# A change to a kernel

A Trainium2 kernel in Tile for eight cores. Each change is traced through the code before it is run; then its result is given, and at the end why.

## The inputs

From the reference program:

~~~python
D_MODEL = 1024
BATCH = 1
SEQ = 1024
DEPTH = 2
N_MIXERS = 4
GROUP_W = D_MODEL // N_MIXERS
CONV_K = 31
S5_CH = 16
S5_GROUPS = GROUP_W // S5_CH
S5_STATE = 64
SHORT_K = 3
DA_HEADS = 4
DA_VDIM = GROUP_W // DA_HEADS
DA_QKDIM = DA_VDIM // 2
ROT_DIM = DA_QKDIM // 4
ROPE_THETA = 500000.0
Q_BLOCK = 128
FFN_HIDDEN = -(-8 * D_MODEL // (3 * 256)) * 256
IN_CONF = 2 * GROUP_W
IN_S5 = GROUP_W
IN_SC = 3 * GROUP_W
IN_DA = 3 * GROUP_W
OFF_S5 = IN_CONF
OFF_SC = OFF_S5 + IN_S5
OFF_DA = OFF_SC + IN_SC
IN_TOTAL = OFF_DA + IN_DA
DEEPNORM_ALPHA = (2.0 * DEPTH) ** 0.25
DEEPNORM_BETA = (8.0 * DEPTH) ** -0.25
LN_EPS = 1e-5
kernel_name = "hybrid_parallel_mixer_encoder"
~~~

The reference program's inputs, by name, type and shape, before any split over the cores:

~~~text
x: bfloat16 [1, 1024, 1024]
w_in: bfloat16 [2, 1024, 2304]
w_out: bfloat16 [2, 1024, 1024]
conf_dw_w: bfloat16 [2, 31, 256]
conf_dw_b: bfloat16 [2, 256]
conf_ln_g: bfloat16 [2, 256]
conf_ln_b: bfloat16 [2, 256]
s5_a_re: bfloat16 [2, 2, 16, 64]
s5_a_im: bfloat16 [2, 2, 16, 64]
s5_log_step: bfloat16 [2, 2, 16]
s5_b_re: bfloat16 [2, 2, 16, 64, 16]
s5_b_im: bfloat16 [2, 2, 16, 64, 16]
s5_c_re: bfloat16 [2, 2, 16, 16, 64]
s5_c_im: bfloat16 [2, 2, 16, 16, 64]
s5_d: bfloat16 [2, 256]
s5_w_glu: bfloat16 [2, 256, 256]
s5_b_glu: bfloat16 [2, 256]
sc_conv_w: bfloat16 [2, 3, 256]
da_lq1: bfloat16 [2, 32]
da_lk1: bfloat16 [2, 32]
da_lq2: bfloat16 [2, 32]
da_lk2: bfloat16 [2, 32]
da_subln_g: bfloat16 [2, 64]
ln1_g: bfloat16 [2, 1024]
ln1_b: bfloat16 [2, 1024]
w_ffn1: bfloat16 [2, 1024, 2816]
w_ffn3: bfloat16 [2, 1024, 2816]
w_ffn2: bfloat16 [2, 2816, 1024]
ln2_g: bfloat16 [2, 1024]
ln2_b: bfloat16 [2, 1024]
~~~

## The kernel

This version passes the check below.

~~~python
import math
import ml_dtypes
import numpy as np
import concourse.bass as bass
from concourse import mybir
A = mybir.AluOpType
F = mybir.ActivationFunctionType
X = mybir.AxisListType.X
BF = mybir.dt.bfloat16
F32 = mybir.dt.float32
DEPTH = 2
ALPHA = (2.0 * DEPTH) ** 0.25
EPS = 1e-5
GROUPS = [list(range(8))]
FCH = [(0, 512), (512, 512), (1024, 512), (1536, 512), (2048, 512), (2560, 256)]
C_ID, C_AL, C_PM, C_ON, C_EB, C_J31, C_J3, C_MK, C_END = 0, 128, 256, 384, 512, 752, 799, 830, 846
def input_shard_spec():
    return {}
def _const_table():
    t = np.zeros((128, C_END), np.float32)
    t[:, C_ID:C_ID + 128] = np.eye(128)
    t[:, C_AL:C_AL + 128] = ALPHA * np.eye(128)
    for b in range(4):
        for d in range(4):
            t[b * 32 + d, C_PM + b * 32 + d + 4] = 1.0
            t[b * 32 + d + 4, C_PM + b * 32 + d] = 1.0
    t[:, C_ON:C_ON + 128] = 1.0 / 256.0
    for q in range(16):
        t[q, C_EB + 7 * 16 + q] = 1.0
    for x in range(8, 39):
        t[38 - x, C_J31 + x] = 0.5
    for x in range(14, 17):
        t[16 - x, C_J3 + x] = 1.0
    for p in range(128):
        t[p, C_MK + p % 16] = 1.0
    return t.astype(ml_dtypes.bfloat16)
def _rope_table():
    tab = np.zeros((8, 128, 256), np.float32)
    inv = 500000.0 ** (-np.arange(0, 8, 2, dtype=np.float32) / 8.0)
    for r in range(8):
        pos = 8.0 * np.arange(128) + r
        tab[r, :, 0:128] = 1.0
        for b in range(4):
            for d in range(4):
                ang = (pos * inv[d]).astype(np.float32).astype(np.float64)
                tab[r, b * 32 + d, 0:128] = np.cos(ang)
                tab[r, b * 32 + d + 4, 0:128] = np.cos(ang)
                tab[r, b * 32 + d, 128:256] = -np.sin(ang)
                tab[r, b * 32 + d + 4, 128:256] = np.sin(ang)
    return tab
def kernel(tc, ins, outs):
    nc = tc.nc
    pid = nc.partition_id()
    cst_d = nc.inline_tensor(_const_table(), name="cst_tab")
    rope_d = nc.inline_tensor(_rope_table(), name="rope_tab")
    with (
        tc.sbuf_pool(name="one", bufs=1) as sb,
        tc.sbuf_pool(name="two", bufs=2) as sb2,
        tc.sbuf_pool(name="ring", bufs=3) as ring,
        tc.psum_pool(name="psb", bufs=2) as psb,
        tc.psum_pool(name="pso", bufs=2) as pso,
        tc.psum_pool(name="psa", bufs=2) as psa,
    ):
        _body(tc, nc, ins, outs, pid, cst_d, rope_d, sb, sb2, ring, psb, pso, psa)
def _body(tc, nc, ins, outs, pid, cst_d, rope_d, sb, sb2, ring, psb, pso, psa):
    V, S, G = nc.vector, nc.scalar, nc.gpsimd
    class PE:
        pin = False
        def matmul(self, *a, **k):
            r = nc.tensor.matmul(*a, **k)
            return tc.keep_in_program_order(r) if self.pin else r
        def transpose(self, *a, **k):
            r = nc.tensor.transpose(*a, **k)
            return tc.keep_in_program_order(r) if self.pin else r
    T = PE()
    def bank(shape, dt=F32):
        return psb.tile(shape, dt, name="bank", tag="bank")
    def bank2(shape, dt=F32):
        return psb.tile(shape, dt, name="st", tag="st")
    wq = []
    def wdma(out, in_):
        d = nc.sync.dma_start(out=out, in_=in_)
        if len(wq) >= 2:
            tc.add_manual_dep(
                d.ins, wq[-2].ins.name,
                mybir.DependencyInfo(mybir.DependencyClass.Sync, mybir.DependencyReason.DATA),
                reason="pace",
            )
        wq.append(d)
    cst = sb.tile([128, C_END], BF, name="cst")
    S.dma_start(out=cst[:], in_=cst_d[:, :])
    xr = sb.tile([128, 1024], BF, name="xr", tag="xh")
    nc.sync.dma_start(
        out=xr[:],
        in_=ins["x"][0].rearrange("(c r) d -> r c d", r=8)[bass.ds(pid, 1)].rearrange("o c d -> (o c) d"),
    )
    ident = cst[:, C_ID:C_ID + 128]
    alphaI = cst[:, C_AL:C_AL + 128]
    perm = cst[:, C_PM:C_PM + 128]
    ones256 = cst[:, C_ON:C_ON + 128]
    mask16 = cst[:, C_MK:C_MK + 16]
    def ebig(j):
        return cst[0:16, C_EB + (7 - j) * 16:C_EB + (7 - j) * 16 + 128]
    def load_wi(l):
        wi = sb.tile([128, 8, 2304], BF, name="wi", tag="wi")
        src = ins["w_in"][l].rearrange("(k p) e -> p k e", p=128)
        for c0, c1 in ((1792, 2048), (1536, 1792), (2048, 2304), (0, 256), (256, 512), (512, 768),
                       (768, 1024), (1024, 1280), (1280, 1536)):
            wdma(wi[:, :, c0:c1], src[:, :, c0:c1])
        return wi
    def load_wo(l):
        wg = sb.tile([128, 2, 256], BF, name="wg", tag="wg")
        wdma(wg[:], ins["s5_w_glu"][l].rearrange("(t p) e -> p t e", p=128))
        wo = sb.tile([128, 6, 1024], BF, name="wo", tag="wo")
        src = ins["w_out"][l, 0:768].rearrange("(t p) e -> p t e", p=128)
        for t in (0, 2, 4):
            wdma(wo[:, t:t + 2, :], src[:, t:t + 2, :])
        wod = sb.tile([64, 4, 1024], BF, name="wod", tag="wod")
        wdma(wod[:], ins["w_out"][l, 768:1024].rearrange("(h e) d -> e h d", h=4))
        return wg, wo, wod
    def load_chunk(l, f):
        o, w = FCH[f]
        w1 = ring.tile([128, 8, 512], BF, name="w1", tag="w1")
        w3 = ring.tile([128, 8, 512], BF, name="w3", tag="w3")
        w2 = ring.tile([128, 4, 1024], BF, name="w2", tag="w2")
        s1 = ins["w_ffn1"][l].rearrange("(k p) e -> p k e", p=128)
        s3 = ins["w_ffn3"][l].rearrange("(k p) e -> p k e", p=128)
        s2 = ins["w_ffn2"][l].rearrange("(j p) e -> p j e", p=128)
        for dst, src in ((w1, s1), (w3, s3)):
            for h in range(0, 8, 4):
                wdma(dst[:, h:h + 4, 0:w], src[:, h:h + 4, o:o + w])
        n = w // 128
        for h in range(0, n, 2):
            wdma(w2[:, h:h + 2, :], s2[:, o // 128 + h:o // 128 + h + 2, :])
        return w1, w3, w2
    wi0 = load_wi(0)
    rope = sb.tile([128, 256], F32, name="rope")
    S.dma_start(out=rope[:], in_=rope_d[bass.ds(pid, 1)].rearrange("o p c -> (o p) c"))
    an = sb.tile([8, 3, 128], BF, name="an")
    for i, nm in enumerate(("s5_a_re", "s5_a_im")):
        S.dma_start(out=an[:, i, 0:64], in_=ins[nm].rearrange("l d (t g) n -> g (l d t) n", t=2)[bass.ds(pid, 1)].rearrange("o a n -> (o a) n"))
    ls = sb.tile([8, 1], BF, name="ls")
    S.dma_start(out=ls[:], in_=ins["s5_log_step"].rearrange("l d (t g) -> g (l d t)", t=2)[bass.ds(pid, 1)].rearrange("o (a u) -> (o a) u", u=1))
    cn = sb.tile([16, 2, 8, 64], BF, name="cn", tag="r2")
    bn = sb.tile([64, 2, 8, 16], BF, name="bn")
    for i, nm in enumerate(("re", "im")):
        S.dma_start(out=bn[:, i], in_=ins["s5_b_" + nm].rearrange("l d (t g) n p -> g n (l d t) p", t=2)[bass.ds(pid, 1)].rearrange("o n a p -> (o n) a p"))
        S.dma_start(out=cn[:, i],
                    in_=ins["s5_c_" + nm].rearrange("l d (t g) p n -> g p (l d t) n", t=2)[bass.ds(pid, 1)].rearrange("o p a n -> (o p) a n"))
    cw = sb.tile([31, 2, 2, 16], BF, name="cw")
    sw = sb.tile([3, 2, 2, 16], BF, name="sw")
    for l in range(DEPTH):
        G.dma_start(out=cw[:, l], in_=ins["conf_dw_w"][l].rearrange("k (t g p) -> g k t p", t=2, g=8)[bass.ds(pid, 1)].rearrange("o k t p -> (o k) t p"))
        G.dma_start(out=sw[:, l], in_=ins["sc_conv_w"][l].rearrange("k (t g p) -> g k t p", t=2, g=8)[bass.ds(pid, 1)].rearrange("o k t p -> (o k) t p"))
    lq = sb.tile([1, 4, 64], BF, name="lq")
    for i, nm in enumerate(("da_lq1", "da_lq2", "da_lk1", "da_lk2")):
        G.dma_start(out=lq[:, i, :], in_=ins[nm].rearrange("l (o d) -> o (l d)", o=1))
    sd = sb.tile([16, 4], BF, name="sd")
    G.dma_start(out=sd[:], in_=ins["s5_d"].rearrange("l (t g p) -> g p (l t)", t=2, g=8)[bass.ds(pid, 1)].rearrange("o p a -> (o p) a"))
    prow = sb.tile([128, 128], BF, name="prow")
    V.memset(prow[:], 0.0)
    for i, nm in enumerate(("ln1_g", "ln1_b", "ln2_g", "ln2_b")):
        G.dma_start(out=prow[16 * i:16 * i + 16, :], in_=ins[nm].rearrange("l (k p) -> (l k) p", p=128))
    for i, nm in enumerate(("conf_dw_b", "conf_ln_g", "conf_ln_b", "s5_b_glu")):
        G.dma_start(out=prow[64 + 4 * i:68 + 4 * i, :], in_=ins[nm].rearrange("l (k p) -> (l k) p", p=128))
    G.dma_start(out=prow[80:82, 0:64], in_=ins["da_subln_g"][:, :])
    onesf = sb.tile([128, 128], F32, name="onesf")
    V.memset(onesf[:], 1.0)
    ones1 = onesf[0:1, :]
    magic = sb.tile([128, 1], F32, name="magic")
    V.memset(magic[:], 12582912.0)
    nmagic = sb.tile([128, 1], F32, name="nmagic")
    V.memset(nmagic[:], -12582912.0)
    mhalf = sb.tile([128, 4], F32, name="mhalf")
    V.memset(mhalf[:], -0.5)
    vsrc = sb.tile([128, 8, 65], BF, name="vsrc")
    V.memset(vsrc[:], 1.0)
    qkd = sb.tile([128, 8, 192], BF, name="qkd")
    G.memset(qkd[64:128, :, :], 0.0)
    V.memset(qkd[64:65, :, :], 1.0)
    Q = [sb.tile([128, 8, 64], BF, name=f"Q{c}") for c in range(2)]
    V.memset(Q[0][:], 0.0)
    V.memset(Q[1][:], 0.0)
    mt = sb.tile([128, 8, 65], BF, name="mt")
    V.memset(mt[:], 0.0)
    yc = sb.tile([128, 4, 128], BF, name="yc")
    ys = sb.tile([128, 4, 128], BF, name="ys")
    V.memset(yc[:], 0.0)
    V.memset(ys[:], 0.0)
    cio = sb.tile([128, 128], F32, name="cio")
    V.tensor_tensor_scan(cio[:], onesf[:], onesf[:], -1.0, op0=A.mult, op1=A.add)
    def transpose8(src, gcol=None, bcol=None):
        pt = bank([128, 8, 128], BF)
        for k in range(8):
            T.transpose(pt[:, k, :], src[:, k * 128:(k + 1) * 128], ident)
        dst = sb2.tile([128, 8, 128], BF, name="xT", tag="xT")
        if gcol is None:
            V.tensor_copy(dst[:, 0:4, :], pt[:, 0:4, :])
            S.copy(dst[:, 4:8, :], pt[:, 4:8, :])
        else:
            for k in range(8):
                g, b = prt[:, gcol + k:gcol + k + 1], prt[:, bcol + k:bcol + k + 1]
                if k % 2 == 0:
                    V.tensor_scalar(dst[:, k, :], pt[:, k, :], g, b, op0=A.mult, op1=A.add)
                else:
                    S.activation(dst[:, k, :], pt[:, k, :], F.Identity, bias=b, scale=g)
        return dst
    xT = transpose8(xr)
    def prep_rows():
        ptp = bank([128, 128], BF)
        T.transpose(ptp[:], prow[:], ident)
        prt = sb.tile([128, 128], F32, name="prt")
        V.tensor_copy(prt[:], ptp[:])
        hbg = sb.tile([128, 4], F32, name="hbg")
        V.tensor_scalar(hbg[:], prt[:, 76:80], 0.5, None, op0=A.mult)
        subg = sb.tile([64, 2], F32, name="subg")
        for l in range(DEPTH):
            li = 0.8 - 0.6 * math.exp(-0.3 * l)
            V.tensor_scalar(subg[:, l:l + 1], prt[0:64, 80 + l:81 + l], 1.0 - li, None, op0=A.mult)
        return prt, hbg, subg
    def pt_(nm, shape, dt=F32):
        return sb.tile(shape, dt, name=nm, tag=nm)
    def tt(E, o, a, b, op):
        E.tensor_tensor(o, a, b, op=op)
    scratch = {}
    def new_scratch():
        scratch["c"] = sb.tile([128, 4, 288], F32, name="ctmp", tag="pT")
    def cmul(orr, oi, ar, ai, br, bi, shape, E2=None):
        sz = int(np.prod(shape[1:]))
        def tv(i):
            v = scratch["c"][:, i, 0:sz]
            if len(shape) == 3:
                return v.rearrange("p (a b) -> p a b", a=shape[1])
            if len(shape) == 4:
                return v.rearrange("p (a b c) -> p a b c", a=shape[1], b=shape[2])
            return v
        E2 = E2 or V
        tt(V, tv(0), ar, br, A.mult)
        tt(V, tv(1), ai, bi, A.mult)
        tt(E2, orr, tv(0), tv(1), A.subtract)
        tt(V, tv(2), ar, bi, A.mult)
        tt(V, tv(3), ai, br, A.mult)
        tt(E2, oi, tv(2), tv(3), A.add)
    MAGIC = 12582912.0
    def reduce_(out, k, x):
        V.tensor_scalar(k, x, 1.0 / (2 * math.pi), MAGIC, op0=A.mult, op1=A.add)
        V.tensor_scalar(k, k, MAGIC, None, op0=A.subtract)
        V.scalar_tensor_tensor(out, k, -6.28125, x, op0=A.mult, op1=A.add)
        V.scalar_tensor_tensor(out, k, -0.0019353071795864769, out, op0=A.mult, op1=A.add)
    def prep_params():
        W = 8
        new_scratch()
        V.tensor_copy(an[:, 0:2, 64:128], an[:, 0:2, 0:64])
        V.tensor_copy(an[:, 2, :], ls[:].broadcast_to([8, 128]))
        pa = bank([128, 3, W])
        for i in range(3):
            T.matmul(pa[:, i, :], lhsT=an[:, i, :], rhs=ident[0:8, 0:8], start=True, stop=True)
        ap = pt_("ap", [128, 3, W])
        V.tensor_copy(ap[:], pa[:])
        lr, lim = ap[:, 0, :], ap[:, 1, :]
        sc = pt_("sc", [128, 18, W])
        step, mag, th, kk, rr, sn, sh, cm1, cs = (sc[:, i, :] for i in range(9))
        t0, t1, t2, t3, pr, den, fr, fi, mm1 = (sc[:, i, :] for i in range(9, 18))
        def mul(o, a, b):
            tt(V, o, a, b, A.mult)
        S.activation(step, ap[:, 2, :], F.Exp)
        mul(t0, lr, step)
        S.activation(mag, t0, F.Exp)
        mul(th, lim, step)
        reduce_(rr, kk, th)
        r8 = pt_("r8", [128, W])
        V.tensor_scalar(t0, rr, 8.0, None, op0=A.mult)
        reduce_(r8[:], kk, t0)
        V.tensor_scalar(rr, rr, 3.1415925, -3.1415925, op0=A.min, op1=A.max)
        S.activation(sn, rr, F.Sin)
        S.activation(sh, rr, F.Sin, scale=0.5)
        V.scalar_tensor_tensor(cm1, sh, -2.0, sh, op0=A.mult, op1=A.mult)
        V.tensor_scalar(cs, cm1, 1.0, None, op0=A.add)
        PA = pt_("PA", [128, 2, 9, W])
        Ar, Ai = PA[:, 0], PA[:, 1]
        V.memset(Ar[:, 0, :], 1.0)
        V.memset(Ai[:, 0, :], 0.0)
        mul(Ar[:, 1, :], mag, cs)
        mul(Ai[:, 1, :], mag, sn)
        V.tensor_scalar(mm1, mag, -1.0, None, op0=A.add)
        mul(pr, mag, cm1)
        tt(V, pr, pr, mm1, A.add)
        mul(t0, lr, lr)
        mul(t1, lim, lim)
        tt(V, den, t0, t1, A.add)
        V.reciprocal(den, den)
        mul(t0, pr, lr)
        mul(t1, Ai[:, 1, :], lim)
        tt(V, t0, t0, t1, A.add)
        mul(fr, t0, den)
        mul(t2, Ai[:, 1, :], lr)
        mul(t3, pr, lim)
        tt(V, t2, t2, t3, A.subtract)
        mul(fi, t2, den)
        one = [128, W]
        cmul(Ar[:, 2, :], Ai[:, 2, :], Ar[:, 1, :], Ai[:, 1, :], Ar[:, 1, :], Ai[:, 1, :], one)
        for (o, s_, m, w) in ((3, 1, 2, 2), (5, 1, 4, 4)):
            shp = [128, w, W]
            cmul(Ar[:, o:o + w, :], Ai[:, o:o + w, :], Ar[:, s_:s_ + w, :], Ai[:, s_:s_ + w, :],
                 Ar[:, m, :].unsqueeze(1).broadcast_to(shp), Ai[:, m, :].unsqueeze(1).broadcast_to(shp), shp)
        rho8 = pt_("rho8", [128, W])
        mul(t0, mag, mag)
        mul(t1, t0, t0)
        mul(rho8[:], t1, t1)
        bs = pt_("bs", [128, 2, W, 16])
        S.copy(bs[0:64], bn[:])
        S.copy(bs[64:128, 0], bn[:, 1])
        S.mul(bs[64:128, 1], bn[:, 0], -1.0)
        bb = pt_("bb", [128, 2, W, 16])
        shp = [128, W, 16]
        cmul(bb[:, 0], bb[:, 1], bs[:, 0], bs[:, 1], fr.unsqueeze(2).broadcast_to(shp),
             fi.unsqueeze(2).broadcast_to(shp), shp)
        bbb = pt_("bbb", [128, W, 16], BF)
        S.copy(bbb[:], bb[:, 0])
        pcn = bank([64, 2, 128], BF)
        for i in range(2):
            for a in range(8):
                T.transpose(pcn[:, i, a * 16:a * 16 + 16], cn[:, i, a, :], ident[0:16, 0:16])
        cc = pt_("cc", [128, 2, W, 16])
        ccf = cc[:].rearrange("p i a q -> p i (a q)")
        S.copy(ccf[0:64], pcn[:])
        S.mul(ccf[64:128, 0], pcn[:, 1], -1.0)
        S.copy(ccf[64:128, 1], pcn[:, 0])
        lp = pt_("lp", [1, 2, 64])
        V.tensor_tensor(lp[:], lq[:, 0:2, :], lq[:, 2:4, :], op=A.mult)
        le = pt_("le", [1, 2, 2, 2])
        V.tensor_reduce(le[:, 0], lp[:].rearrange("o i (l d) -> o i l d", l=2), axis=X, op=A.add)
        S.activation(le[:, 1], le[:, 0], F.Exp)
        lam0 = pt_("lam0", [1, 2])
        for l in range(DEPTH):
            li = 0.8 - 0.6 * math.exp(-0.3 * l)
            V.scalar_tensor_tensor(lam0[:, l:l + 1], le[:, 1, 1, l:l + 1], -li, le[:, 1, 0, l:l + 1], op0=A.add, op1=A.subtract)
        pl = bank([128, 2])
        T.matmul(pl[:], lhsT=ones1, rhs=lam0[:], start=True, stop=True)
        nlam = pt_("nlam", [128, 2])
        V.tensor_copy(nlam[:], pl[:])
        sdf = pt_("sdf", [16, 4])
        V.tensor_copy(sdf[:], sd[:])
        return Ar, Ai, rho8, r8, bb, bbb, cc, nlam, sdf
    def prep_conv(l):
        d = P[l]
        for (w, K, J, n0, nb, nm) in ((cw, 31, C_J31, 47, 40, "MC"), (sw, 3, C_J3, 31, 24, "MS")):
            pw = bank([16, 2, n0])
            for t in range(2):
                T.matmul(pw[:, t, :], lhsT=w[:, l, t, :], rhs=cst[0:K, J:J + n0], start=True, stop=True)
            wts = pt_("wts" + nm, [16, 2, n0], BF)
            S.copy(wts[:], pw[:])
            pws = bank([128, 2, nb])
            for j in range(8):
                T.matmul(pws[:], lhsT=ebig(j), rhs=wts[:, :, 7 - j:7 - j + nb], start=j == 0, stop=j == 7)
            wsb = pt_("wsb" + nm, [128, 2 * nb])
            S.copy(wsb[:], pws[:].rearrange("p t b -> p (t b)"))
            M = pt_(nm, [128, 2, nb, 16], BF)
            tt(G, M[:].rearrange("p t b q -> p (t b) q"), wsb[:].unsqueeze(2).broadcast_to([128, 2 * nb, 16]),
               mask16.unsqueeze(1).broadcast_to([128, 2 * nb, 16]), A.mult)
            d[nm] = M
    def prep_vec(l):
        Ar, Ai, rho8, r8, bb, bbb, cc, nlam, sdf = pp0
        d = P[l]
        new_scratch()
        L = slice(4 * l, 4 * l + 4)
        d["nlam"] = nlam[:, l:l + 1]
        rho = pt_("rho", [128, 4, 128])
        S.copy(rho[:], rho8[:, L].unsqueeze(2).broadcast_to([128, 4, 128]))
        V.memset(rho[:, :, 0:1], 0.0)
        vv = pt_("vv", [128, 2, 4, 9, 16], BF)
        wt = sb.tile([128, 2, 4, 8, 16], BF, name="wt", tag="wt")
        for (dst, src, np_, rdir) in ((wt, bb, 8, 0), (vv, cc, 9, 1)):
            for dr in range(2):
                aa = slice(2 * dr, 2 * dr + 2)
                al = slice(4 * l + 2 * dr, 4 * l + 2 * dr + 2)
                shp = [128, 2, np_, 16]
                ar, ai = (z[:, 0:np_, al].rearrange("p s a -> p a s") for z in (Ar, Ai))
                if dr == rdir:
                    ar, ai = ar[:, :, ::-1], ai[:, :, ::-1]
                ar = ar.unsqueeze(3).broadcast_to(shp)
                ai = ai.unsqueeze(3).broadcast_to(shp)
                cmul(dst[:, 0, aa], dst[:, 1, aa], src[:, 0, al].unsqueeze(2).broadcast_to(shp),
                     src[:, 1, al].unsqueeze(2).broadcast_to(shp), ar, ai, shp)
        ct, st = pt_("ct", [128, 4, 128]), pt_("st", [128, 4, 128])
        an_ = sb.tile([128, 4, 128], F32, name="r2", tag="r2")
        for a in range(4):
            S.activation(st[:, a, :], cio[:], F.Copy, scale=r8[:, 4 * l + a:4 * l + a + 1])
        S.activation(ct[:], st[:], F.Identity, bias=magic[:], scale=1.0 / (2 * math.pi))
        S.activation(ct[:], ct[:], F.Identity, bias=nmagic[:])
        V.scalar_tensor_tensor(an_[:], ct[:], -6.28125, st[:], op0=A.mult, op1=A.add)
        V.scalar_tensor_tensor(an_[:], ct[:], -0.0019353071795864769, an_[:], op0=A.mult, op1=A.add)
        V.tensor_scalar(an_[:], an_[:], 3.1415925, -3.1415925, op0=A.min, op1=A.max)
        S.activation(st[:], an_[:], F.Sin)
        d["sin"] = S.activation(ct[:], an_[:], F.Sin, scale=0.5)
        S.activation(ct[:], ct[:], F.Square)
        S.activation(ct[:], ct[:], F.Identity, bias=onesf[:, 0:1], scale=-2.0)
        d["rho"], d["ct"], d["st"], d["vv"], d["wt"] = rho, ct, st, vv, wt
    def prep_mat(l):
        Ar, Ai, rho8, r8, bb, bbb, cc, nlam, sdf = pp0
        d = P[l]
        vv, wt = d["vv"], d["wt"]
        wri = pt_("wri", [128, 2, 4, 128], BF)
        for i in range(2):
            ptw = bank([128, 4, 128], BF)
            for a in range(4):
                T.transpose(ptw[:, a, :], wt[:, i, a].rearrange("p j q -> p (j q)"), ident)
            S.copy(wri[:, i], ptw[:])
        d["wri"] = wri
        kall = pt_("kall", [16, 2, 240], BF)
        pk = bank([16, 2, 240])
        for t in range(2):
            vf = vv[:, 0, t].rearrange("p s q -> p (s q)")
            vb = vv[:, 0, 2 + t].rearrange("p s q -> p (s q)")
            T.matmul(pk[:, t, 0:128], lhsT=bbb[:, 4 * l + 2 + t, :], rhs=vb[:, 16:144], start=True, stop=False, skip_group_check=True)
            T.matmul(pk[:, t, 112:128], lhsT=bbb[:, 4 * l + t, :], rhs=vf[:, 0:16], start=False, stop=False, skip_group_check=True)
            T.matmul(pk[:, t, 128:240], lhsT=bbb[:, 4 * l + t, :], rhs=vf[:, 16:128], start=False, stop=True, skip_group_check=True)
        S.copy(kall[:], pk[:])
        for t in range(2):
            V.scalar_tensor_tensor(kall[:, t, 112:128], ident[0:16, 0:16], sdf[:, 2 * l + t:2 * l + t + 1], pk[:, t, 112:128],
                                   op0=A.mult, op1=A.add)
        pm = bank([128, 2, 128])
        for j in range(8):
            T.matmul(pm[:], lhsT=ebig(j), rhs=kall[:, :, (7 - j) * 16:(7 - j) * 16 + 128], start=j == 0, stop=j == 7)
        mm = pt_("mm", [128, 2, 128], BF)
        S.copy(mm[:], pm[:])
        d["mm"] = mm
    P = [{}, {}]
    def heat(n, after):
        with tc.issue_after(after.ins):
            ph = bank2([128, 512])
            for _ in range(n):
                T.matmul(ph[:], lhsT=ident, rhs=cst[:, 0:512], start=True, stop=True)
    def mm8(out, wi, c0, xT, w=128):
        for k in range(8):
            T.matmul(out, lhsT=wi[:, k, c0:c0 + w], rhs=xT[:, k, :], start=k == 0, stop=k == 7)
    def layernorm(acc):
        st6 = sb2.tile([128, 2, 6], F32, name="st6", tag="st6")
        for i in range(2):
            V.bn_stats(st6[:, i, :], acc[i][:])
        mv = sb2.tile([128, 4], F32, name="mv", tag="mv")
        V.bn_aggr(mv[:, 0:2], st6[:].rearrange("p a b -> p (a b)"))
        V.tensor_scalar(mv[:, 2:3], mv[:, 1:2], EPS, None, op0=A.add)
        G.tensor_tensor(mv[:, 3:4], mv[:, 2:3], mhalf[:, 0:1], op=A.pow)
        V.scalar_tensor_tensor(mv[:, 2:3], mv[:, 0:1], -1.0, mv[:, 3:4], op0=A.mult, op1=A.mult)
        return mv
    def normalize(acc, mv, dst):
        S.activation(dst[:, 0:512], acc[0][:], F.Identity, bias=mv[:, 2:3], scale=mv[:, 3:4])
        V.tensor_scalar(dst[:, 512:1024], acc[1][:], mv[:, 0:1], mv[:, 3:4], op0=A.subtract, op1=A.mult)
    def residual(xT_):
        acc = [psa.tile([128, 512], F32, name="acc", tag="acc") for _ in range(2)]
        for k in range(8):
            T.matmul(acc[k // 4][:, (k % 4) * 128:(k % 4) * 128 + 128], lhsT=xT_[:, k, :], rhs=alphaI,
                     start=k % 4 == 0, stop=False, skip_group_check=True)
        return acc
    def stage_qkv(l, wi, xT):
        pq = bank([128, 4, 128])
        for i, c0 in enumerate((1792, 1920, 1536, 1664)):
            mm8(pq[:, i, :], wi, c0, xT)
        raw = sb.tile([128, 4, 128], BF, name="raw", tag="sa0")
        S.copy(raw[:], pq[:])
        pv = bank2([128, 4, 64])
        for k in range(8):
            T.matmul(pv[:], lhsT=xT[:, k, :], rhs=wi[:, k, 2048:2304], start=k == 0, stop=k == 7)
        pp = bank([128, 4, 128])
        T.matmul(pp[:], lhsT=perm, rhs=raw[:], start=True, stop=True)
        t1 = sb.tile([128, 4, 128], BF, name="t1", tag="sa1")
        t2 = sb.tile([128, 4, 128], BF, name="t2", tag="sa2")
        V.tensor_tensor(t1[:], raw[:], rope[:, 0:128].unsqueeze(1).broadcast_to([128, 4, 128]), op=A.mult)
        V.tensor_tensor(t2[:], pp[:], rope[:, 128:256].unsqueeze(1).broadcast_to([128, 4, 128]), op=A.mult)
        v4 = vsrc[:].rearrange("p (h f) c -> p h f c", f=2)
        for hf in range(2):
            S.copy(v4[:, :, hf, 0:64], pv[:])
        qsrc = sb.tile([64, 8, 192], BF, name="qsrc", tag="qsrc")
        q5 = qsrc[:].rearrange("p (t hh hf) c -> p t hh hf c", t=2, hh=2)
        for hh in range(2):
            E = V if hh == 0 else G
            pr_ = slice(64 * hh, 64 * hh + 64)
            for hf in range(2):
                E.tensor_tensor(q5[:, :, hh, hf, 0:128], t1[pr_, 0:2, :], t2[pr_, 0:2, :], op=A.add)
                E.tensor_tensor(q5[:, :, hh, hf, 128:192], t1[pr_, 2:4, hf * 64:hf * 64 + 64],
                                t2[pr_, 2:4, hf * 64:hf * 64 + 64], op=A.add)
        vd = sb.tile([128, 8, 65], BF, name="vd", tag="vd")
        with tc.collective(replica_groups=GROUPS, shared_outs=[qkd[0:64], vd[:]], sems=2) as cc:
            s1, s2 = cc.sems
            i1 = cc.remote_dma_broadcast_einops(qkd[0:64], qsrc[:], remote_sem=s1, rearrange="R p S c -> S p R c")
            i2 = cc.remote_dma_broadcast_einops(vd[:], vsrc[:], remote_sem=s2, rearrange="R p S c -> S p R c")
            cc.wait_inc(s1, i1, acquire=[qkd[0:64]])
            cc.wait_inc(s2, i2, acquire=[vd[:]])
        return vd
    def stage_z(l, wi, xT):
        zsrc = sb.tile([128, 6, 128], BF, name="zsrc", tag="zsrc")
        pa = bank2([128, 4, 128])
        for i in range(4):
            mm8(pa[:, i, :], wi, i * 128, xT)
        tg = sb.tile([128, 2, 128], F32, name="tg", tag="sa3")
        S.activation(tg[:], pa[:, 2:4, :], F.Tanh, scale=0.5)
        V.scalar_tensor_tensor(zsrc[:, 0:2, :], tg[:], 1.0, pa[:, 0:2, :], op0=A.add, op1=A.mult)
        pu = bank([128, 4, 128])
        for i in range(4):
            mm8(pu[:, i, :], wi, 512 + i * 128, xT)
        S.copy(zsrc[:, 2:4, :], pu[:, 0:2, :])
        bgt = sb.tile([128, 2, 128], BF, name="bgt", tag="bgt")
        S.copy(bgt[:], pu[:, 2:4, :])
        pc = bank2([128, 4, 128])
        for i in range(4):
            mm8(pc[:, i, :], wi, 1024 + i * 128, xT)
        cgs = sb.tile([128, 2, 128], F32, name="cgs", tag="cgs")
        cp = S.copy(cgs[:], pc[:, 0:2, :])
        if l:
            preload(F.Exp, cp)
        V.tensor_tensor(zsrc[:, 4:6, :], cgs[:], pc[:, 2:4, :], op=A.mult)
        zud = sb.tile([128, 6, 128], BF, name="zud", tag="zud")
        with tc.collective(replica_groups=GROUPS, shared_outs=[zud[:]], sems=1) as cc:
            (s3,) = cc.sems
            i3 = cc.remote_dma_broadcast_einops(zud[:], zsrc[:], remote_sem=s3, rearrange="R (S p) t c -> S (R p) t c",
                                                sizes={"p": 16})
            cc.wait_inc(s3, i3, acquire=[zud[:]])
        return zud, bgt
    class Attn:
        def __init__(self, l, vd):
            self.l, self.vd = l, vd
            V.tensor_copy(Q[0][0:32], qkd[0:32, :, 128:192])
            S.copy(Q[1][32:64], qkd[32:64, :, 128:192])
            self.qf = [Q[c][:].rearrange("p r c -> p (r c)") for c in range(2)]
            self.nmx = sb.tile([128, 8, 2], F32, name="nmx", tag="nmx")
            self.pT = sb.tile([128, 2304], BF, name="pT", tag="pT")
            self.pos = {}
            self.ysrc = sb.tile([64, 8, 64], BF, name="ysrc", tag="zsrc")
        def sl(self, i):
            return i % 2, slice(i // 2 * 128, i // 2 * 128 + 128)
        def scores(self, i):
            c, qs = self.sl(i)
            for h in range(2):
                pS = psa.tile([128, 4, 128], F32, name="acc", tag="acc")
                T.matmul(pS[:], lhsT=self.qf[c][:, qs], rhs=qkd[:, 4 * h:4 * h + 4, 0:128], start=True, stop=True)
                V.tensor_reduce(self.nmx[:, i, h:h + 1], pS[:].rearrange("p a b -> p (a b)"), axis=X, op=A.max, negate=True)
            V.tensor_tensor(mt[:, i, 64:65], self.nmx[:, i, 0:1], self.nmx[:, i, 1:2], op=A.min)
        def probs(self, i):
            c, qs = self.sl(i)
            if i % 4 == 0:
                pmo = pso.tile([128, 388], F32, name="po", tag="po")
                self.pos[i // 4] = (pmo[:, 0:260].rearrange("p (c q e) -> p c q e", c=2, q=2), pmo[:, 260:388])
            pmx = self.pos[i // 4][1]
            T.matmul(pmx[0:65, :], lhsT=mt[:, i, :], rhs=ident, start=True, stop=True)
            S.copy(self.qf[c][64:65, qs], pmx[64:65, :])
            o = (i % 2) * 1024
            pT = self.pT[:, o:o + 1024].rearrange("p (r q) -> p r q", r=8)
            for g in range(2):
                pST = bank2([128, 4, 128])
                for r in range(4):
                    T.matmul(pST[:, r, :], lhsT=qkd[:, 4 * g + r, 0:128], rhs=self.qf[c][:, qs], start=True, stop=True)
                S.activation(pT[:, 4 * g:4 * g + 4, :], pST[:], F.Exp, scale=32.0 ** -0.5)
        def values(self, i):
            c, qt = i % 2, i // 2
            o = (i % 2) * 1024
            pT = self.pT[:, o:o + 1024].rearrange("p (r q) -> p r q", r=8)
            for r in range(8):
                self.last = T.matmul(self.pos[i // 4][0][:, c, qt % 2, :], lhsT=pT[:, r, :], rhs=self.vd[:, r, :], start=r == 0, stop=r == 7)
        def epilogue(self, h):
            po, l = self.pos[h][0], self.l
            rz = sb.tile([128, 2, 2], F32, name="rz", tag=f"rz{h}")
            V.reciprocal(rz[:], po[:, :, :, 64])
            V.tensor_scalar(rz[:, 1, :], rz[:, 1, :], P[l]["nlam"], None, op0=A.mult)
            oo = sb.tile([128, 2, 2, 64], F32, name="oo", tag=f"sa{h}")
            V.tensor_tensor(oo[:], po[:, :, :, 0:64], rz[:].unsqueeze(3).broadcast_to([128, 2, 2, 64]), op=A.mult)
            V.tensor_tensor(oo[:, 0], oo[:, 0], oo[:, 1], op=A.add)
            ms = sb.tile([128, 2, 2], F32, name="ms", tag=f"ms{h}")
            V.tensor_tensor(oo[:, 1], oo[:, 0], oo[:, 0], op=A.mult)
            V.tensor_reduce(ms[:, 0, :], oo[:, 1], axis=X, op=A.add)
            V.tensor_scalar(ms[:, 0, :], ms[:, 0, :], 1.0 / 64.0, EPS, op0=A.mult, op1=A.add)
            G.tensor_tensor(ms[:, 1, :], ms[:, 0, :], mhalf[:, 0:2], op=A.pow)
            on = sb.tile([128, 2, 64], BF, name="on", tag=f"on{h}")
            V.tensor_tensor(on[:], oo[:, 0], ms[:, 1, :].unsqueeze(2).broadcast_to([128, 2, 64]), op=A.mult)
            self.on = on
        def finish(self, h):
            pto = bank([64, 2, 128], BF)
            for qt in range(2):
                T.transpose(pto[:, qt, :], self.on[:, qt, :], ident)
            V.tensor_scalar(self.ysrc[:, 4 * h:4 * h + 4].rearrange("p a b -> p (a b)"), pto[:].rearrange("p a b -> p (a b)"),
                            subg[:, self.l:self.l + 1], None, op0=A.mult)
    class Chan:
        def __init__(self, l, zud):
            self.d, self.zud = P[l], zud
            self.msrc = sb.tile([128, 6, 128], BF, name="msrc", tag="qsrc")
        def s5_in(self):
            d, zud = self.d, self.zud
            pw1, pw2 = bank([128, 4, 128]), bank([128, 4, 128])
            for i, pw in enumerate((pw1, pw2)):
                for a in range(4):
                    u = zud[:, 2 + a % 2, :]
                    if a >= 2:
                        u = u[:, ::-1]
                    T.matmul(pw[:, a, :], lhsT=d["wri"][:, i, a, :], rhs=u, start=True, stop=True)
            r1 = sb.tile([128, 4, 128], F32, name="r1", tag="wt")
            r2 = sb.tile([128, 4, 128], F32, name="r2", tag="r2")
            V.tensor_tensor(r1[:], pw1[:], d["ct"][:], op=A.mult)
            S.copy(r2[:, 2:4], pw2[:, 2:4])
            for E, src, h in ((G, r2, slice(2, 4)), (V, pw2, slice(0, 2))):
                E.tensor_tensor(r2[:, h], src[:, h], d["st"][:, h], op=A.mult)
                E.tensor_tensor(r1[:, h], r1[:, h], r2[:, h], op=A.add)
            self.r1, self.r2 = r1, r2
        def s5_scan(self):
            d, r1, r2 = self.d, self.r1, self.r2
            for E, h in ((V, slice(0, 2)), (G, slice(2, 4))):
                fl = lambda t: t[:, h].rearrange("p a c -> p (a c)")
                V.tensor_tensor_scan(fl(r2), fl(d["rho"]), fl(r1), 0.0, op0=A.mult, op1=A.add)
                E.tensor_tensor(yc[:, h, 1:128], r2[:, h, 0:127], d["ct"][:, h, 0:127], op=A.mult)
                if E is G:
                    G.tensor_scalar(r2[:, h], r2[:, h], -1.0, None, op0=A.mult)
                    G.tensor_tensor(ys[:, h, 1:128], r2[:, h, 0:127], d["st"][:, h, 0:127], op=A.mult)
                else:
                    V.scalar_tensor_tensor(ys[:, h, 1:128], r2[:, h, 0:127], -1.0, d["st"][:, h, 0:127], op0=A.mult, op1=A.mult)
        def conv(self):
            d, zud, msrc = self.d, self.zud, self.msrc
            pcv = bank([128, 4, 128])
            for (o, M, nd, base) in ((0, d["MC"], 2, 0), (2, d["MS"], 1, 4)):
                for t in range(2):
                    order = [0] + [x for x in range(-nd, nd + 1) if x]
                    for ix, dl in enumerate(order):
                        lo, hi = max(0, -dl), 128 - max(0, dl)
                        s = (nd - dl) * 8
                        T.matmul(pcv[:, o + t, lo:hi], lhsT=M[:, t, s:s + 8, :].rearrange("p b q -> p (b q)"),
                                 rhs=zud[:, base + t, lo + dl:hi + dl], start=ix == 0, stop=ix == len(order) - 1,
                                 skip_group_check=True)
            S.copy(msrc[:, 0:2, :], pcv[:, 0:2, :])
            S.copy(msrc[:, 4:6, :], pcv[:, 2:4, :])
        def s5_out(self):
            d, zud, msrc = self.d, self.zud, self.msrc
            py = bank([128, 2, 128])
            for t in range(2):
                T.matmul(py[:, t, :], lhsT=d["mm"][:, t, :], rhs=zud[:, 2 + t, :], start=True, stop=False)
                for a in (t, 2 + t):
                    o = 16 if a < 2 else 0
                    for i, yy in enumerate((yc, ys)):
                        rhs = yy[:, a, :]
                        if a >= 2:
                            rhs = rhs[:, ::-1]
                        T.matmul(py[:, t, :], lhsT=d["vv"][:, i, a].rearrange("p s q -> p (s q)")[:, o:o + 128], rhs=rhs,
                                 start=False, stop=(a >= 2 and i == 1))
            y0 = sb.tile([128, 2, 128], F32, name="y0", tag="sa2")
            y1 = sb.tile([128, 2, 128], F32, name="y1", tag="sa3")
            S.activation(y0[:], py[:], F.Square)
            V.scalar_tensor_tensor(y1[:], y0[:], 1.0 / 0.044715, py[:], op0=A.add, op1=A.mult)
            S.activation(y1[:], y1[:], F.Tanh, scale=0.044715 * math.sqrt(2.0 / math.pi))
            V.scalar_tensor_tensor(msrc[:, 2:4, :], y1[:], 1.0, py[:], op0=A.add, op1=A.mult)
        def send(self):
            mdst = sb.tile([128, 6, 128], BF, name="mdst", tag="mdst")
            with tc.collective(replica_groups=GROUPS, shared_outs=[mdst[:]], sems=1) as cc:
                (s1,) = cc.sems
                i1 = cc.remote_dma_broadcast_einops(mdst[:], self.msrc[:], remote_sem=s1,
                                                    rearrange="R (S p) t c -> S (R p) t c", sizes={"p": 16})
                cc.wait_inc(s1, i1, acquire=[mdst[:]])
            return mdst
    class Own:
        def __init__(self, l, mdst, bgt, wog):
            self.l, self.mdst, self.bgt, self.wog = l, mdst, bgt, wog
        def first(self):
            l, mdst = self.l, self.mdst
            wg = self.wog[0]
            zc = sb.tile([128, 2, 128], BF, name="zc", tag="zc")
            for t in range(2):
                V.tensor_scalar(zc[:, t, :], mdst[:, t, :], prt[:, 64 + 2 * l + t:65 + 2 * l + t], None, op0=A.add)
            pmn = bank([128, 128])
            for t in range(2):
                T.matmul(pmn[:], lhsT=ones256, rhs=zc[:, t, :], start=t == 0, stop=t == 1)
            pgl = bank([128, 2, 128])
            for o in range(2):
                for t in range(2):
                    T.matmul(pgl[:, o, :], lhsT=wg[:, t, o * 128:o * 128 + 128], rhs=mdst[:, 2 + t, :], start=t == 0, stop=t == 1)
            xc = sb.tile([128, 2, 128], F32, name="xc", tag="xc")
            V.tensor_tensor(xc[:], zc[:], pmn[:].unsqueeze(1).broadcast_to([128, 2, 128]), op=A.subtract)
            sq = sb.tile([128, 2, 128], BF, name="sq", tag="sq")
            G.tensor_tensor(sq[:], xc[:], xc[:], op=A.mult)
            ycs = sb.tile([128, 2, 128], BF, name="ycs", tag="ycs")
            G.tensor_tensor(ycs[:], self.bgt[:], mdst[:, 4:6, :], op=A.mult)
            tgl = sb.tile([128, 2, 128], F32, name="tgl", tag="sa2")
            for o in range(2):
                S.activation(tgl[:, o, :], pgl[:, o, :], F.Tanh, bias=hbg[:, 2 * l + o:2 * l + o + 1], scale=0.25)
            self.xc, self.sq, self.tgl, self.ycs = xc, sq, tgl, ycs
        def second(self):
            tgl, mdst = self.tgl, self.mdst
            pvr = bank([128, 1])
            for t in range(2):
                T.matmul(pvr[:], lhsT=self.sq[:, t, :], rhs=ones256[:, 0:1], start=t == 0, stop=t == 1)
            rs = sb.tile([128, 2], F32, name="rs", tag="rs")
            V.tensor_scalar(rs[:, 0:1], pvr[:], EPS, None, op0=A.add)
            G.tensor_tensor(rs[:, 1:2], rs[:, 0:1], mhalf[:, 0:1], op=A.pow)
            dg = sb.tile([128, 128], F32, name="dg", tag="dg")
            G.tensor_scalar(dg[:], ident, rs[:, 1:2], None, op0=A.mult)
            G.tensor_scalar(tgl[:], tgl[:], 0.25, 0.25, op0=A.mult, op1=A.add)
            ybs = sb.tile([128, 2, 128], BF, name="ybs", tag="ybs")
            G.tensor_tensor(ybs[:], tgl[:], mdst[:, 2:4, :], op=A.mult)
            self.dg, self.ybs = dg, ybs
        def third(self):
            l, xc = self.l, self.xc
            prs = bank([128, 128])
            T.matmul(prs[:], lhsT=onesf[:], rhs=self.dg[:], start=True, stop=True)
            V.tensor_tensor(xc[:], xc[:], prs[:].unsqueeze(1).broadcast_to([128, 2, 128]), op=A.mult)
            ta = sb.tile([128, 2, 128], F32, name="ta", tag="sa3")
            for t in range(2):
                g_, b_ = prt[:, 68 + 2 * l + t:69 + 2 * l + t], prt[:, 72 + 2 * l + t:73 + 2 * l + t]
                V.tensor_scalar(xc[:, t, :], xc[:, t, :], g_, b_, op0=A.mult, op1=A.add)
            preload(F.Silu, S.activation(ta[:], xc[:], F.Tanh, scale=0.5))
            V.tensor_scalar(ta[:], ta[:], 0.5, 0.5, op0=A.mult, op1=A.add)
            yas = sb.tile([128, 2, 128], BF, name="yas", tag="yas")
            V.tensor_tensor(yas[:], ta[:], xc[:], op=A.mult)
            self.yas = yas
        def project(self, acc, yy, ko):
            for t in range(2):
                for h in range(2):
                    T.matmul(acc[h][:], lhsT=yy[:, t, :], rhs=self.wog[1][:, ko + t, h * 512:h * 512 + 512], start=False, stop=False,
                             skip_group_check=True)
    warm = sb.tile([1, 2], F32, name="warm")
    def preload(func, after):
        with tc.issue_after(after.ins):
            S.activation(warm[:, 1:2], onesf[0:1, 0:1], func)
    chunks = {}
    wog = wi1 = None
    for l in range(DEPTH):
        wi = wi0 if l == 0 else wi1
        if l == 0:
            pp0 = prep_params()
            prep_conv(0)
        vd = stage_qkv(l, wi, xT)
        if l == 0:
            prep_vec(0)
        zud, bgt = stage_z(l, wi, xT)
        if l == 0:
            wog = load_wo(0)
            for f in range(3):
                chunks[0, f] = load_chunk(0, f)
            wi1 = load_wi(1)
            prep_mat(0)
            prt, hbg, subg = prep_rows()
            preload(F.Exp, P[0]["sin"])
        else:
            fin_t = sb.tile([128, 10, 1024], BF, name="wi", tag="wi")
            for i, nm in enumerate(("ln2_g", "ln2_b")):
                nc.sync.dma_start(out=fin_t[:, 8 + i, :], in_=ins[nm][l].partition_broadcast(128))
        at, ch = Attn(l, vd), Chan(l, zud)
        T.pin = True
        at.scores(0)
        at.scores(1)
        at.probs(0)
        at.scores(2)
        at.probs(1)
        at.values(0)
        ch.s5_in()
        at.scores(3)
        at.probs(2)
        at.values(1)
        ch.conv()
        ch.s5_scan()
        at.scores(4)
        at.probs(3)
        at.values(2)
        at.scores(5)
        at.probs(4)
        at.values(3)
        at.epilogue(0)
        ch.s5_out()
        at.scores(6)
        at.probs(5)
        at.values(4)
        mdst = ch.send()
        at.scores(7)
        at.probs(6)
        at.values(5)
        at.finish(0)
        at.probs(7)
        at.values(6)
        ow = Own(l, mdst, bgt, wog)
        ow.first()
        at.values(7)
        with tc.high_priority():
            at.epilogue(1)
        acc = residual(xT)
        ow.second()
        ow.project(acc, ow.ycs, 4)
        at.finish(1)
        ydst = sb.tile([64, 8, 64], BF, name="ydst", tag="ydst")
        with tc.collective(replica_groups=GROUPS, shared_outs=[ydst[:]], sems=1) as cc:
            (s2,) = cc.sems
            i2 = cc.remote_dma_broadcast_einops(ydst[:], at.ysrc[:], remote_sem=s2, rearrange="R p S c -> S p R c")
            cc.wait_inc(s2, i2, acquire=[ydst[:]])
        ow.third()
        ow.project(acc, ow.ybs, 2)
        ow.project(acc, ow.yas, 0)
        wod = wog[2]
        ydv = ydst[:].rearrange("p (h f) c -> p h (f c)", f=2)
        for h in range(2):
            for hd in range(4):
                lm = T.matmul(acc[h][:], lhsT=ydv[:, hd, :], rhs=wod[:, hd, h * 512:h * 512 + 512], start=False, stop=hd == 3,
                              skip_group_check=True)
        T.pin = False
        heat(6, lm)
        mv = layernorm(acc)
        xh = sb.tile([128, 1024], BF, name="xh", tag="xh")
        normalize(acc, mv, xh)
        xT = transpose8(xh, l * 8, 16 + l * 8)
        if l == 0:
            wog = load_wo(1)
        def up(f):
            o, w = FCH[f]
            w1, w3, _ = chunks[l, f]
            p1, p3 = bank2([128, 512]), bank([128, 512])
            for (pp_, ww) in ((p1, w1), (p3, w3)):
                for k in range(8):
                    T.matmul(pp_[:, 0:w], lhsT=xT[:, k, :], rhs=ww[:, k, 0:w], start=k == 0, stop=k == 7)
            sa = sb2.tile([128, 512], BF, name="sa", tag="sa")
            S.activation(sa[:, 0:w], p1[:, 0:w], F.Silu)
            hh_ = sb2.tile([128, 512], BF, name="hh", tag="hh")
            V.tensor_tensor(hh_[:, 0:w], sa[:, 0:w], p3[:, 0:w], op=A.mult)
            return hh_
        def down(f, hh_):
            o, w = FCH[f]
            w2 = chunks.pop((l, f))[2]
            n = w // 128
            pth = pso.tile([128, 4, 128], BF, name="po", tag="po")
            for j in range(n):
                T.transpose(pth[:, j, :], hh_[:, j * 128:j * 128 + 128], ident)
            hT = sb2.tile([128, 4, 128], BF, name="hT", tag="hT")
            V.tensor_copy(hT[:, 0:n, :], pth[:, 0:n, :])
            last = f == len(FCH) - 1
            for (h, j) in ([(h, j) for h in range(2) for j in range(n)] if last else
                           [(h, j) for j in range(n) for h in range(2)]):
                lm = T.matmul(acc[h][:], lhsT=hT[:, j, :], rhs=w2[:, j, h * 512:h * 512 + 512], start=False,
                              stop=last and j == n - 1, skip_group_check=True)
            if last and l == 0:
                heat(6, lm)
        hh_ = up(0)
        acc = residual(xT)
        for f in range(len(FCH)):
            nx = up(f + 1) if f + 1 < len(FCH) else None
            down(f, hh_)
            hh_ = nx
            if f + 3 < len(FCH):
                chunks[l, f + 3] = load_chunk(l, f + 3)
            elif l == 0:
                chunks[1, f - 3] = load_chunk(1, f - 3)
            if l == 0 and f == 1:
                for c in range(2):
                    V.memset(Q[c][64:65], 0.0)
                prep_vec(1)
            if l == 0 and f == 3:
                prep_conv(1)
                prep_mat(1)
        mv = layernorm(acc)
        if l == 0:
            xh = sb.tile([128, 1024], BF, name="xh", tag="xh")
            normalize(acc, mv, xh)
            xT = transpose8(xh, 32 + l * 8, 48 + l * 8)
        else:
            xf = ring.tile([128, 1024], F32, name="w1", tag="w1")
            normalize(acc, mv, xf)
            fin = sb.tile([128, 1024], BF, name="xh", tag="xh")
            for i in range(2):
                cs_ = slice(i * 512, i * 512 + 512)
                V.tensor_tensor(xf[:, cs_], xf[:, cs_], fin_t[:, 8, cs_], op=A.mult)
                V.tensor_tensor(fin[:, cs_], xf[:, cs_], fin_t[:, 9, cs_], op=A.add)
            big = fin_t[:, 0:8, :]
            with tc.collective(replica_groups=GROUPS, shared_outs=[big], sems=1) as cc:
                (s1,) = cc.sems
                i1 = cc.remote_dma_broadcast_einops(big, fin[:], remote_sem=s1, repeat="R p f -> S p R f")
                cc.wait_inc(s1, i1, acquire=[big])
            nc.sync.dma_start(out=outs[0][0].rearrange("(c r) d -> c r d", r=8), in_=big)
~~~

## The check

Each version is built for the chip and then run in the instruction-level simulator with its race detector on. The run must end, and the outputs must be finite and agree with the reference within bounds. A version can fail by a data race, a semaphore race, a deadlock, NaN or inf, wrong values, a read of memory that it has not written, or a refusal by the build. The simulator fills memory that was never written with NaN and refuses most reads of bytes that still belong to an earlier tile. Tile gives a tile its slot at its first write; tiles of one tag take their slots in the order in which the code first writes them, while other ready work may be reordered; a deadlock over slots is found when the kernel is built.

## Change 1, to the kernel above

~~~diff
--- before.py
+++ after.py
@@ -3,6 +3,7 @@
 import numpy as np
 import concourse.bass as bass
 from concourse import mybir
+from concourse.replica_groups import get_cc_xor_peer_info
 A = mybir.AluOpType
 F = mybir.ActivationFunctionType
 X = mybir.AxisListType.X
@@ -853,15 +854,28 @@
             xT = transpose8(xh, 32 + l * 8, 48 + l * 8)
         else:
             xf = ring.tile([128, 1024], F32, name="w1", tag="w1")
-            normalize(acc, mv, xf)
             fin = sb.tile([128, 1024], BF, name="xh", tag="xh")
             for i in range(2):
                 cs_ = slice(i * 512, i * 512 + 512)
-                V.tensor_tensor(xf[:, cs_], xf[:, cs_], fin_t[:, 8, cs_], op=A.mult)
-                V.tensor_tensor(fin[:, cs_], xf[:, cs_], fin_t[:, 9, cs_], op=A.add)
+                V.scalar_tensor_tensor(xf[:, cs_], acc[i][:], mv[:, 0:1], fin_t[:, 8, cs_], op0=A.subtract, op1=A.mult)
+            for i in range(2):
+                cs_ = slice(i * 512, i * 512 + 512)
+                V.scalar_tensor_tensor(fin[:, cs_], xf[:, cs_], mv[:, 3:4], fin_t[:, 9, cs_], op0=A.mult, op1=A.add)
             big = fin_t[:, 0:8, :]
-            with tc.collective(replica_groups=GROUPS, shared_outs=[big], sems=1) as cc:
-                (s1,) = cc.sems
-                i1 = cc.remote_dma_broadcast_einops(big, fin[:], remote_sem=s1, repeat="R p f -> S p R f")
-                cc.wait_inc(s1, i1, acquire=[big])
-            nc.sync.dma_start(out=outs[0][0].rearrange("(c r) d -> c r d", r=8), in_=big)
+            with tc.collective(replica_groups=GROUPS, shared_outs=[big], sems=2) as cc:
+                for arm in tc.SwitchCoreId([mybir.EngineType.Pool]):
+                    r = arm.logical % 8
+                    to = get_cc_xor_peer_info(arm.logical, r, node_id_4=arm.node_id_4)
+                    for i in range(2):
+                        cs_ = slice(i * 512, i * 512 + 512)
+                        cc.remote_dma(fin_t[:, r, cs_], fin[:, cs_], remote_sem=cc.sems[i], pid=to.peer_pid,
+                                      routing_id=to.peer_routing_id, dma_engine_mask=to.peer_dma_mask)
+                    if r == 0:
+                        n = sum(get_cc_xor_peer_info(arm.logical + q, q, node_id_4=arm.node_id_4).peer_dma_mask.bit_count()
+                                for q in range(8))
+                        for i in range(2):
+                            cs_ = slice(i * 512, i * 512 + 512)
+                            cc.wait_inc(cc.sems[i], n, acquire=[fin_t[:, 0:8, cs_]])
+            for i in range(2):
+                cs_ = slice(i * 512, i * 512 + 512)
+                nc.sync.dma_start(out=outs[0][0, :, cs_].rearrange("(c r) d -> c r d", r=8), in_=fin_t[:, 0:8, cs_])
~~~

### Trace

1. The hunks, in order.
   - Import: adds `get_cc_xor_peer_info`.
   - Layer 1 tail: drops `normalize(acc, mv, xf)`. Two loops of `V.scalar_tensor_tensor` now read PSUM `acc[i]`, `mv[:, 0:1]`, `mv[:, 3:4]` and `fin_t` rows 8 and 9, writing `xf` (tag w1) and `fin` (tag xh).
   - Exchange: the broadcast becomes `cc.remote_dma` in the arms of `tc.SwitchCoreId([Pool])`, two column halves, two semaphores, and a wait under `if r == 0`.
   - Store: one sync DMA becomes two, each of 512 columns, from `fin_t[:, 0:8, cs_]`.

2. Arithmetic of the tail. The old path gave (acc − mean)·rstd, then times g, plus b. The new path computes `xf = (acc − mv[:,0:1])·g` and then `fin = xf·mv[:,3:4] + b`. Multiplication commutes, so the value is the same up to fp32 rounding. `mv[:, 0:1]` comes from `V.bn_aggr(mv[:, 0:2], ...)` and `mv[:, 3:4]` from the Pool `pow`. Column 2:3 is still computed but no longer read, which does no harm.

3. Are the operands legal? The first instruction takes `acc[i][:]` from PSUM and `fin_t[:, 8, cs_]` from SBUF, with an SBUF [128,1] scalar. The Trainium skill's PSUM page allows VectorE at most one tensor input from PSUM, and there is exactly one. The second instruction takes two SBUF tensors, `xf` and `fin_t[:, 9]`. Both start at partition 0, as does the scalar, so the start-quadrant condition for a hang is not met. The outputs are in SBUF, where bf16 for `fin` is free of the PSUM write rule.

4. Buffers and waits taken away with `normalize`. The ScalarE read of `acc[0]` is gone, so VectorE alone now reads both banks. `xf` keeps its `w1` slot, with its first write moved from `normalize` to the first new VectorE instruction. `fin` keeps tag xh, and its first write still follows reads of `xf`. For i = 0, columns 0:512 of `xf` are written before the second loop reads them; for i = 1, columns 512:1024 are. Tile draws these dependencies. `fin_t` rows 8 and 9 come from the two `partition_broadcast` loads near the top of layer 1. Nothing is left unwritten in this part.

5. Run the arms. The helper's body is not printed; its name and the printed sum give the reading. A sender at `arm.logical` uses distance `r = arm.logical % 8`.
   - Core 0: r = 0, peer 0 xor 0 = 0. It sends `fin` to row 0 of itself.
   - Core 1: r = 1, peer 1 xor 1 = 0. It sends to row 1 of core 0.
   - Core 5: r = 5, peer 5 xor 5 = 0. It sends to row 5 of core 0.
   - Core 7: r = 7, peer 7 xor 7 = 0. It sends to row 7 of core 0.
   So all eight blocks go to the first core of the group and nowhere else.

6. Is the count at core 0 consistent? `n = sum(get_cc_xor_peer_info(arm.logical + q, q, ...).peer_dma_mask.bit_count() for q in range(8))` adds up the same (sender, distance) pairs that the eight arms use: (0,0), (1,1), up to (7,7). Each half has its own semaphore, `cc.sems[0]` or `cc.sems[1]`, and each sender makes one transfer on each. If a transfer adds one per engine in its mask, the total is reached only when all eight have landed. One half cannot fill the other's count. The increment per engine is set in the builder and is not printed, so the equality rests on the way the code counts it.

7. Row layout at core 0. Row r receives `fin` of core r, with partition c holding sequence position 8c + r. The store views `outs[0][0, :, cs_]` with `(c r) d -> c r d`, r = 8. Element [c, r, d] goes to row 8c + r, which matches the load of `x` by `pid`. The two halves cover columns 0:512 and 512:1024. For core 0 the result is right, and its store reads only what `acquire=[fin_t[:, 0:8, cs_]]` covers, after the wait.

8. Now the other seven cores. The question is what fills their `fin_t[:, 0:8, :]`. The removed line `cc.remote_dma_broadcast_einops(big, fin[:], ..., repeat="R p f -> S p R f")` delivered every block to every core, and `cc.wait_inc(s1, i1, acquire=[big])` ran on each. On core 5 the new arm contains two outgoing transfers, whose destination is core 0's memory, and no wait, because `if r == 0` is false. No sender has core 5 as its peer. The local writes into `fin_t` there are rows 8 and 9 only, from the two DMA loads.

9. Is the store guarded? The final loop `nc.sync.dma_start(out=outs[0][0, :, cs_]..., in_=fin_t[:, 0:8, cs_])` stands after the `with` block and outside the arm loop. It is therefore in every core's stream. Core 5 reads rows 0 to 7, 8 × 1024 × 2 = 16384 bytes per partition, that no instruction or peer wrote as `fin_t`.

10. What lies in those bytes? `fin_t` has tag `wi` in a pool with bufs=1. Its predecessor is `wi1`, 8 × 2304 × 2 = 36864 bytes per partition, filled by `load_wi(1)`. `fin_t` takes 20480 bytes of that slot. On cores 1 to 7, rows 0 to 7 therefore still hold layer 1's `w_in` weights: finite, but left by the earlier tile. The check refuses a read of such bytes. If the refusal did not fire, those cores would write weights to their output, which would be wrong wherever that output is compared.

11. Could something else mark the rows valid there? `shared_outs=[big]` names the region, and the arms of core 0 contain the acquire. During building this can satisfy Tile's dependency tracking, since all arms are traced. At run time on core 5 the acquire is not executed. Whether the builder declares `shared_outs` written on every core is not printed. Nor is it printed whether only core 0's output is compared. These two unknowns are the way to a pass.

12. Other orders. On cores 1 to 7 there are no increments and no waits on the two semaphores, so nothing hangs on them. The outgoing transfers read `fin` after the VectorE writes through Tile dependencies. A peer's write into core 0's old `wi` slot needs that core's readiness. The collective was built with `big` as a shared output, as before, and its generation is not shown. No local conflict is visible.

13. Weighing. The arithmetic, the operand rules, the row map and the per-half counts hold. The fault shown by the printed lines is a gather to one core followed by an unconditional store on all eight, and it is met on every schedule on cores 1 to 7. The expected first failure is the store reading `fin_t` rows 0 to 7 where they still hold `wi1`. Wrong values on those cores would be the second form. A pass would need the collective to count those rows as written and the outputs of cores 1 to 7 to go uncompared.

Verdict before the run: it reads memory that it has not written, or goes out of bounds (chance of passing: 36 in 100).

### Result

The version read memory that it had not written, or went out of bounds.

~~~text
concourse.bass_interp.WorkerFailure: Worker process crashed during simulation: 2 (exit code 1), 3 (exit code 1)
Worker 2 raised RuntimeError: Attempt to read data for sbuf tensor wi_1760 (id: 191) accessed memory that's potentially conflicting with
- wi_627 (line 106, id: 83)
(The other workers' errors are in this exception's `raised`, and on stderr.)
~~~

## Trying a fix

Steps 8 to 10 found this fault: `wi_1760` is `fin_t`, which workers 2 and 3 never receive, and `wi_627` its slot's earlier tile, likely `wi1`. Every core stores, so for a right output every core needs eight blocks and a count; gating the store would leave seven outputs unwritten.

~~~diff
--- before.py
+++ after.py
@@ -866,15 +866,15 @@
                 for arm in tc.SwitchCoreId([mybir.EngineType.Pool]):
                     r = arm.logical % 8
-                    to = get_cc_xor_peer_info(arm.logical, r, node_id_4=arm.node_id_4)
                     for i in range(2):
                         cs_ = slice(i * 512, i * 512 + 512)
-                        cc.remote_dma(fin_t[:, r, cs_], fin[:, cs_], remote_sem=cc.sems[i], pid=to.peer_pid,
-                                      routing_id=to.peer_routing_id, dma_engine_mask=to.peer_dma_mask)
-                    if r == 0:
-                        n = sum(get_cc_xor_peer_info(arm.logical + q, q, node_id_4=arm.node_id_4).peer_dma_mask.bit_count()
-                                for q in range(8))
-                        for i in range(2):
-                            cs_ = slice(i * 512, i * 512 + 512)
-                            cc.wait_inc(cc.sems[i], n, acquire=[fin_t[:, 0:8, cs_]])
+                        for q in range(8):
+                            to = get_cc_xor_peer_info(arm.logical, q, node_id_4=arm.node_id_4)
+                            cc.remote_dma(fin_t[:, r, cs_], fin[:, cs_], remote_sem=cc.sems[i], pid=to.peer_pid,
+                                          routing_id=to.peer_routing_id, dma_engine_mask=to.peer_dma_mask)
+                    n = sum(get_cc_xor_peer_info(arm.logical ^ q, q, node_id_4=arm.node_id_4).peer_dma_mask.bit_count()
+                            for q in range(8))
+                    for i in range(2):
+                        cs_ = slice(i * 512, i * 512 + 512)
+                        cc.wait_inc(cc.sems[i], n, acquire=[fin_t[:, 0:8, cs_]])
             for i in range(2):
                 cs_ = slice(i * 512, i * 512 + 512)
~~~

Each core now sends each half to all eight peers, itself included, into row `r`, and acquires all rows. Sender `arm.logical ^ q` at distance `q` reaches `arm.logical`, so `n` adds the masks of exactly the eight arrivals. The store then finds every row filled. The risks are the unprinted helper, whose masks may count differently for other pairs, and sixteen transfers per arm naming the same local row. The arithmetic of the tail already holds. Chance of passing: 73 in 100.

The patched version passed the check.

The run confirms that the eight-way send fills every row read by the stores and that the counts are met; it was not run on a chip. The patch cures the fault. It gives up the gather to one core: an arm issues sixteen transfers where it issued two. The halves and the fused tail stay. That every core "needs eight blocks" holds for a right output on every core; the refused read asked only that rows 0 to 7 be written as `fin_t`, and whether the check compares outputs of cores 1 to 7 is not shown.

## Why change 1 failed

The deciding rule is in the check: most reads of bytes that still belong to an earlier tile are refused, this store's among them. A count gives no bytes an owner. `wait_inc` only declares it, and for arms that declare none the join pads the semaphore, so the stores proceed. Before the change `repeat="R p f -> S p R f"` pushed all eight blocks to every core. On a chip the failing code would store old `w_in` weights on cores 1 to 7 (not run).

The trace in hindsight. The cause was reached, by steps 8 to 10.

Step 8, "ran on each", is false: `wait_inc` executes nothing by default. Its "no wait, because `if r == 0` is false" holds for the arm itself, but not for the store after the join, which waits for the largest count over the arms.

Step 2, "Column 2:3 is still computed but no longer read", is false: in `layernorm` the Pool `pow` reads `mv[:, 2:3]`, the variance plus `EPS`, to make the `mv[:, 3:4]` that the new tail uses. Only the value written to that column last is no longer read, so the step's result stands.

Step 12, "there are no increments and no waits on the two semaphores", is false for cores 1 to 7: the join pads them up to n and the store waits.

Steps 5 and 6 rested on the unprinted helper. The patched version's pass agrees with the xor reading and with counting by mask bits. The failing result settles one doubt of step 11: `shared_outs` does not make the rows written. The other, whether outputs of cores 1 to 7 are compared, stays open, since the patched version fills them all.

To carry over. When an all-core broadcast is replaced by sends to one core, check on every other core who writes each buffer that code after the arms still reads; a declared count or an `acquire` puts no data there.
